# A change to a kernel

A Trainium2 kernel in raw Bass for eight cores. Each change is traced through the code before it is run; then its result is given, and at the end why.

## The inputs

From the reference program:

~~~python
D_MODEL = 2048
BATCH = 4
SEQ = 2048
DEPTH = 1
D_MIX = D_MODEL
ATTN_WIDTH = D_MIX // 2
GMLP_WIDTH = D_MIX - ATTN_WIDTH
ATTN_HEAD_DIM = 128
N_ATTN_HEADS = ATTN_WIDTH // ATTN_HEAD_DIM
DIFF_HALF = ATTN_HEAD_DIM // 2
ROPE_DIM = DIFF_HALF // 4
ROPE_THETA = 500000.0
N_GMLP_HEADS = 8
GMLP_HEAD_DIM = GMLP_WIDTH // N_GMLP_HEADS
CHUNK = 128
Q_BLOCK = 128
QK_WIDTH = N_ATTN_HEADS * 2 * DIFF_HALF
IN_WIDTH = 2 * QK_WIDTH + ATTN_WIDTH + 2 * GMLP_WIDTH
D_FF = 5632
CONV_WIDTH = 3
PLE_DIM = 256
EPS = 1e-6
kernel_name = "hybrid_diffattn_gmlp_convffn_encoder"
def setup_inputs(seed: int = 0) -> dict:
    key = jax.random.key(seed)
    ks = jax.random.split(key, 24)
    f32 = jnp.float32
    nrm = lambda k, shape, s: jax.random.normal(k, shape, f32) * s
    gain = lambda k, shape: 1.0 + 0.05 * jax.random.normal(k, shape, f32)
    L = DEPTH
    x = jax.random.normal(ks[0], (BATCH, SEQ, D_MODEL), f32)
    p = jax.random.normal(ks[1], (DEPTH, BATCH, SEQ, PLE_DIM), f32)
    positions = jnp.broadcast_to(jnp.arange(SEQ, dtype=jnp.int32), (BATCH, SEQ))
    return {
        "x": x,
        "p": p,
        "positions": positions,
        "g_mix": gain(ks[2], (L, D_MODEL)),
        "w_in": nrm(ks[3], (L, D_MODEL, IN_WIDTH), D_MODEL ** -0.5),
        "lambda_q1": nrm(ks[4], (L, DIFF_HALF), 0.1),
        "lambda_k1": nrm(ks[5], (L, DIFF_HALF), 0.1),
        "lambda_q2": nrm(ks[6], (L, DIFF_HALF), 0.1),
        "lambda_k2": nrm(ks[7], (L, DIFF_HALF), 0.1),
        "g_subln": gain(ks[8], (L, ATTN_HEAD_DIM)),
        "gmlp_ln_g": gain(ks[9], (L, GMLP_WIDTH)),
        "gmlp_ln_b": nrm(ks[10], (L, GMLP_WIDTH), 0.02),
        "w_spatial": nrm(ks[11], (L, N_GMLP_HEADS, CHUNK, CHUNK), CHUNK ** -0.5),
        "b_spatial": gain(ks[12], (L, N_GMLP_HEADS, CHUNK)),
        "w_out": nrm(ks[13], (L, D_MIX, D_MODEL), D_MIX ** -0.5),
        "g_ffn": gain(ks[14], (L, D_MODEL)),
        "w_up": nrm(ks[15], (L, D_MODEL, 2 * D_FF), D_MODEL ** -0.5),
        "conv_w": nrm(ks[16], (L, CONV_WIDTH, 2 * D_FF), CONV_WIDTH ** -0.5),
        "conv_b": nrm(ks[17], (L, 2 * D_FF), 0.02),
        "w_down": nrm(ks[18], (L, D_FF, D_MODEL), D_FF ** -0.5),
        "g_ple": gain(ks[19], (L, D_MODEL)),
        "w_ple_gate": nrm(ks[20], (L, D_MODEL, D_MODEL), D_MODEL ** -0.5),
        "w_ple_up": nrm(ks[21], (L, PLE_DIM, D_MODEL), PLE_DIM ** -0.5),
        "g_final": gain(ks[22], (D_MODEL,)),
    }
~~~

## The kernel

This version passes the check below. Parts that the changes do not touch are left out, as marked.

~~~python
import itertools
import math
import types
from contextlib import ExitStack
import numpy as np
import concourse.bass as bass
import concourse.mybir as mybir
from concourse.bass_utils import run_bass_kernel_spmd
F32 = mybir.dt.float32
BF16 = mybir.dt.bfloat16
I32 = mybir.dt.int32
AF = mybir.ActivationFunctionType
# ... lines 13 to 15 left out
S = 2048
NOWN = 1024
DFF = 5632
EPS = 1e-6
# ... lines 20 to 31 left out
class Reg:
    __slots__ = ("w", "r", "name")
    def __init__(self, name=""):
        self.w = None
        self.r = {}
        self.name = name
class DSem:
    def __init__(self, sem):
        self.sem = sem
        self.cnt = 0
class Eng:
    def __init__(self, name):
        self.name = name
        self.items = []
        self.sem = None
        self.cnt = 0
# ... lines 48 to 50 left out
class Plan:
    def __init__(self, sems):
        self.pool = list(sems)
# ... lines 54 to 57 left out
    def new_dsem(self):
        d = DSem(self.newsem())
        self.dsems.append(d)
        return d
    def _waits(self, e, reads, writes):
        deps = {}
        def add(tok):
            if tok is None:
                return
            sem, val = tok
            k = id(sem)
            if k in deps:
                if deps[k][1] < val:
                    deps[k] = (sem, val)
            else:
                deps[k] = (sem, val)
# ... lines 74 to 80 left out
        for k, (sem, val) in deps.items():
# ... lines 82 to 86 left out
            waits.append((sem, val))
# ... lines 88 to 97 left out
    def op(self, en, fn, reads=(), writes=(), inc=True):
        e = self.E[en]
        if e.sem is None or (e.cnt >= EPOCH and not e.pending):
            e.sem = self.newsem()
            e.owned.add(id(e.sem))
            e.cnt = 0
        waits = self._waits(e, reads, writes)
        tok = (e.sem, e.cnt + 1)
        e.items.append((waits, _freeze(fn), ("inc", e.sem) if inc else None))
        if inc:
            e.cnt += 1
            e.pending = False
        else:
            e.pending = True
        self._mark(tok, reads, writes)
    def dma(self, en, fn, dsem, reads=(), writes=(), after=()):
        e = self.E[en]
        waits = self._waits(e, reads, list(writes) + list(after))
        dsem.cnt += 16
        tok = (dsem.sem, dsem.cnt)
        e.items.append((waits, _freeze(fn), ("dma", dsem.sem)))
        self._mark(tok, reads, writes)
    def inherit(self, new, olds):
        for o in olds:
            for tok in ([o.w] if o.w else []) + list(o.r.values()):
                k = id(tok[0])
                if k not in new.r or new.r[k][1] < tok[1]:
                    new.r[k] = tok
    def barrier(self, engines=("pe", "act", "dve", "pool", "sp")):
        toks = []
        for n, e in self.E.items():
            assert not e.pending
            if e.sem is not None and e.cnt > 0:
                toks.append((e.sem, e.cnt))
        for d in self.dsems:
            if d.cnt > 0:
                toks.append((d.sem, d.cnt))
        for n in engines:
            e = self.E[n]
            waits = []
            for sem, val in toks:
                k = id(sem)
# ... lines 140 to 144 left out
                waits.append((sem, val))
            if waits:
                e.items.append((waits, None, None))
    def replay(self, en, eng):
        for waits, fn, post in self.E[en].items:
            for sem, val in waits:
                eng.wait_ge(sem, val)
# ... lines 152 to 157 left out
NB = 342
BLK = ((0, 342), (342, 342), (684, 342))
NT = 1026
def build_nc():
    nc = bass.Bass("TRN2", target_bir_lowering=False, dynamic_dma_scratch_size=4096)
    def din(name, shape, dt=F32):
        return nc.dram_tensor(name, list(shape), dt, kind="ExternalInput").ap()
    xo_d = din("xo", [2, 8, 128, 1024])
    xa_d = din("xa", [2, 8, 128, 1024])
    xh_d = din("xh", [2, 128, 1024])
# ... lines 168 to 182 left out
    wo_d = din("wo", [16, 128, 2048])
# ... lines 184 to 187 left out
    y_d = nc.dram_tensor("y", [16, 128, NOWN], F32, kind="ExternalOutput").ap()
    TOTAL = 225000 // 4
    with ExitStack() as es:
        big = es.enter_context(nc.sbuf_tensor("big", [128, TOTAL], F32))
        ps = es.enter_context(nc.psum_tensor("ps", [128, 8, 512], F32))
        sems = [es.enter_context(nc.semaphore("s%d" % i)) for i in range(100)]
        P = Plan(sems)
        off = [0]
        def carve(nbytes):
            o = off[0]
            off[0] += (nbytes + 31) // 32 * 32
            assert off[0] <= TOTAL * 4, off[0]
            return o
        def V(o, dt, *dims):
            n = 1
            for d_ in dims:
                n *= d_
            assert o % 4 == 0
            if dt == F32 or dt == I32:
                ap = big[:, o // 4:o // 4 + n]
                if dt == I32:
                    ap = ap.bitcast(I32)
            else:
                ap = big[:, o // 4:o // 4 + (n + 1) // 2].bitcast(BF16)
                if n % 2:
                    ap = ap[:, 0:n]
            if len(dims) == 2:
                ap = ap.rearrange("p (a b) -> p a b", a=dims[0])
            elif len(dims) == 3:
                ap = ap.rearrange("p (a b c) -> p a b c", a=dims[0], b=dims[1])
            return ap
        Z1 = carve(36864)
        Z2 = carve(32768)
        Z3 = carve(32768)
        Z5 = carve(32768)
        Z4 = carve(16640)
        Z6 = carve(16640)
        NW = 6
        ZW = carve(NW * 4096)
        ZT = carve(2 * 4128)
        ZR = carve(4128)
        ZRO = carve(4128)
# ... lines 230 to 235 stand in the diff
        lams = V(carve(32), F32, 8)
        neglam = lams[:, 4:5]
        wsTb = V(carve(2048), BF16, 8, 128)
        cw = V(carve(1408), F32, 88, 4)
        rtok = V(carve(96), F32, 24)
        stat = V(carve(512), F32, 128)
        ZQ = carve(1376)
        invf = V(carve(32), F32, 8)[:, 0:1]
        xga = V(Z1, BF16, 16, 1152)
        xgb = V(Z2, BF16, 16, 1024)
        kT = V(Z3, BF16, 8, 2048)
# ... lines 247 to 254 left out
        TC = V(ZT, F32, 1032)
        TS = V(ZT + 4128, F32, 1032)
        rown = V(ZR, F32, 1032)
        roth = V(ZRO, F32, 1024)
        KS = [V(ZS + i * 2080, BF16, 1040) for i in range(3)]
        KB = [V(ZS + i * 1040, BF16, 512) for i in range(6)]
        RT = [V(Z6 + 8256 + i * 2048, F32, 512) for i in range(4)]
        TO = [V(Z4 + i * 4096, F32, 1024) for i in range(2)]
        posi = V(Z4 + 8192, I32, NT)
        ang = V(Z4 + 12304, F32, NT)
        angk = V(Z6, F32, NT)
        angi = V(Z6 + 4128, I32, NT)
        gel = V(Z2, BF16, 9, 1024)
        biash = V(Z2 + 18432, F32, 8, 128)
        ut = [V(Z2 + 22528 + i * 4128, F32, 1032) for i in range(2)]
# ... lines 270 to 284 stand in the diff
        hg = V(Z5 - 64, BF16, 16, NT)
        ACT_O = [Z3 + i * 2048 for i in range(15)] + [Z4 + i * 2048 for i in range(16)]
        hf = [V(ZT + i * 4128, F32, 1032) for i in range(2)]
        ta = [V(ZR, F32, 1024), V(ZS, F32, 1024)]
        sgb = [V(ZS + 4096, BF16, 1024), V(ZE, BF16, 1024)]
        rffn = V(ZRO, F32, 1032)
        Rb = [Reg("bank%d" % i) for i in range(8)]
        R_c = Reg("const")
# ... lines 293 to 299 left out
        def pe(out, lhsT, rhs, start, stop, reads, writes, inc):
            P.op("pe", lambda e: e.matmul(out, lhsT=lhsT, rhs=rhs, start=start, stop=stop), reads=reads, writes=writes, inc=inc)
        def act(out, in_, func, reads, writes, **kw):
            P.op("act", lambda e: e.activation(out=out, in_=in_, func=func, **kw), reads=reads, writes=writes)
        def tt(out, a, b, op, reads, writes, en="dve"):
            P.op(en, lambda e: e.tensor_tensor(out=out, in0=a, in1=b, op=op), reads=reads, writes=writes)
        def stt(out, a, sc, b, op0, op1, reads, writes):
            P.op("dve", lambda e: e.scalar_tensor_tensor(out=out, in0=a, scalar=sc, in1=b, op0=op0, op1=op1), reads=reads, writes=writes)
        def tsc(out, a, s1, s2, op0, op1, reads, writes, en="dve"):
            if s2 is None:
                P.op(en, lambda e: e.tensor_scalar(out=out, in0=a, scalar1=s1, scalar2=None, op0=op0), reads=reads, writes=writes)
            else:
                P.op(en, lambda e: e.tensor_scalar(out=out, in0=a, scalar1=s1, scalar2=s2, op0=op0, op1=op1), reads=reads, writes=writes)
        def cpy(out, a, reads, writes, en="dve"):
            P.op(en, lambda e: e.tensor_copy(out=out, in_=a), reads=reads, writes=writes)
        WU = []
        def four(w, a, b):
            return [w[a, u] for u in range(4)] if b is None else [w[t] for t in range(a, b)]
# ... lines 318 to 325 stand in the diff
            gr.append((a0_, n_))
            a0_ += n_
        ffn_order = []
        for gi, (p0, npr) in enumerate(gr):
            ffn_order += [("up", gi, p) for p in range(p0 + (1 if gi else 0), p0 + npr)]
            if gi + 1 < len(gr):
                ffn_order.append(("up", gi + 1, gr[gi + 1][0]))
            ffn_order.append(("down", gi, 0))
        for kind, gi, p in ffn_order:
            if kind == "up":
                WU += [wup_d[p], wup_d[44 + p]]
            else:
# ... lines 338 to 343 stand in the diff
                self.once = once
                self.reg = Reg("w")
                self.ds = P.new_dsem()
        wfree = [Slot(ZW + i * 4096) for i in range(NW)]
        wlive = []
        wnext = [0]
        wuse = [0]
        def pump(limit=1000, reads=()):
            while wfree and wnext[0] < min(limit, len(WU)):
                sl = wfree.pop(0)
                src = WU[wnext[0]]
                wnext[0] += 1
                dst = V(sl.o, BF16, 2048) if len(src.shape) == 2 else V(sl.o, BF16, src.shape[1], 128)
                P.dma("pool", lambda e: e.dma_start(out=dst, in_=src), sl.ds, reads=reads, writes=[sl.reg])
                wlive.append(sl)
        def take(n=1):
            got = wlive[wuse[0]:wuse[0] + n]
            assert len(got) == n
            wuse[0] += n
# ... lines 363 to 373 stand in the diff
            P.dma(en, lambda e: e.dma_start(out=dst, in_=src), P.new_dsem(), writes=[cr[nm]], after=after)
        cload("gcols", gcols, gcols_d)
        DS_x = [P.new_dsem() for _ in range(4)]
        x_i = [0]
        sq_i = [0]
        R_XS = [Reg() for _ in range(4)]
        R_SQ = [Reg() for _ in range(2)]
        R_ACC = [Reg(), Reg()]
        R_xgb = [[Reg() for _ in range(16)] for _ in range(2)]
        R_xga = [[Reg() for _ in range(16)] for _ in range(3)]
        x_q = []
        def x_issue(src):
# ... lines 386 to 388 left out
            P.dma("sp", lambda e: e.dma_start(out=XS[s], in_=src), DS_x[s], writes=[R_XS[s]])
            x_q.append(s)
        def load_piece(c0, dst, R_dst, a, i):
# ... lines 392 to 395 left out
            tsc(dst[:, k1, c0:c0 + 512], xs[:, 1, :], gcols[:, 0, k1:k1 + 1], None, ALU.mult, None, [R_XS[s], cr["gcols"]],
# ... lines 397 to 399 left out
            else:
# ... lines 401 to 403 left out
                tt(ACC[a], ACC[a], SQ[q], ALU.add, [R_SQ[q]], [R_ACC[a]])
            if i == 7:
                tt(ACC[a][:, 0:512], ACC[a][:, 0:512], ACC[a][:, 512:1024], ALU.add, [], [R_ACC[a]])
        def load_halo(a, i):
# ... lines 408 to 415 left out
            P.op("dve", lambda e: e.tensor_reduce(out=dst, in_=SQ[q].rearrange("p (k n) -> p n k", k=8), axis=AX.X, op=ALU.add),
                 reads=[R_SQ[q]], writes=[R_ACC[a]])
            if i == 1:
                tt(ACC[a][:, 0:128], ACC[a][:, 0:128], ACC[a][:, 128:256], ALU.add, [], [R_ACC[a]])
                for k in range(1, 16):
                    R_xga[2][k] = R_xga[2][0]
        def lnexp(dst, R_dst):
            act(dst, dst, AF.Ln, [], [R_dst])
            act(dst, dst, AF.Exp, [], [R_dst], scale=-0.5)
        def rstd_bcast(acc, R_acc, n, dst, R_dst, b, scale=1.0 / D):
            pe(ps[:, b, 0:n], onesf, acc, True, True, [R_acc, R_c], [Rb[b]], True)
            tsc(dst, ps[:, b, 0:n], scale, EPS, ALU.mult, ALU.add, [Rb[b]], [R_dst])
            lnexp(dst, R_dst)
        def rstd_tok(acc, R_acc, ntile, t0, R_dst, b):
            for t in range(ntile):
                pe(ps[:, b, t:t + 1], acc[:, t * 128:(t + 1) * 128], onesf[:, 0:1], True, True, [R_acc, R_c], [Rb[b]], t == ntile - 1)
            dst = rtok[:, t0:t0 + ntile]
            tsc(dst, ps[:, b, 0:ntile], 1.0 / D, EPS, ALU.mult, ALU.add, [Rb[b]], [R_dst])
# ... lines 434 to 436 left out
        def lambdas():
            for i in range(2):
                tt(lamt[:, i, :], lamv[:, 2 * i, :], lamv[:, 2 * i + 1, :], ALU.mult, [cr["lamv"]], [R_lam])
                P.op("dve", lambda e: e.tensor_reduce(out=lams[:, i:i + 1], in_=lamt[:, i, :], axis=AX.X, op=ALU.add), writes=[R_lam])
            act(lams[:, 2:4], lams[:, 0:2], AF.Exp, [], [R_lam])
            tt(lams[:, 4:5], lams[:, 3:4], lams[:, 2:3], ALU.subtract, [], [R_lam])
            tsc(lams[:, 4:5], lams[:, 4:5], -0.2, None, ALU.add, None, [], [R_lam])
            tsc(gsubc, gsubc, 0.8, None, ALU.mult, None, [cr["gsub"]], [R_lam])
        def table_steps(which, n, tabs, rstd, R_r, R_t):
# ... lines 446 to 448 left out
            P.inherit(cr["pos"], R_XS + [R_ang])
            P.dma("sp", lambda e: e.dma_start(out=pi, in_=pos_d[which]), P.new_dsem(), writes=[cr["pos"]])
# ... lines 451 to 476 left out
        R_KS = [Reg() for _ in range(3)]
        DS_k = [P.new_dsem() for _ in range(3)]
# ... lines 479 to 482 left out
        def move(st, R_st, ds, pieces, n, dstT, R_list, col, after):
            rg = Reg()
            for d0, hh, s0, m in pieces:
                P.dma("sp", lambda e: e.dma_start(out=dstT[d0:d0 + m, hh, col:col + n], in_=st[s0:s0 + m, 0:n]), ds,
                      reads=[R_st], after=after)
                R_list[hh].append(rg)
            rg.w = (ds.sem, ds.cnt)
# ... lines 490 to 529 left out
        R_tca = [Reg()]
        R_kT = [[[] for _ in range(8)] for _ in range(2)]
# ... lines 532 to 534 left out
        DS_kb = [P.new_dsem() for _ in range(6)]
# ... lines 536 to 548 left out
        def k_mm(t, blk, b):
# ... lines 550 to 552 left out
            wt = V(kslots[t].o, BF16, 16, 128)
# ... lines 554 to 651 left out
        for _ in steps:
# ... lines 653 to 665 left out
        P.dma("sp", lambda e: e.dma_start(out=biash, in_=bsb_d), P.new_dsem(), writes=[R_bias])
        for r in R_KS:
            P.inherit(r, R_KB)
        TB = [(0, 1, 2), (3, 4, 5)]
# ... lines 670 to 693 left out
        TB = [(0, 1, 2), (3, 4, 5)]
        def b3(ap, m=NB):
            return ap[:, 0:3 * m].rearrange("p (a b) -> p a b", a=3)
        def gu_tile(t):
            (sl,) = take()
            wt = V(sl.o, BF16, 16, 128)
            bs = TB[t % 2]
# ... lines 701 to 722 left out
        tsc(mr, bnmv[:, :, 1], EPS, None, ALU.add, None, [], [R_bn])
        lnexp(mr, R_bn)
        R_RQ = [R_ut[0], R_ut[1], Reg(), Reg()]
        vn_work = list(range(9))
        def vn_hook():
            for t in vn_work[:2]:
                P.op("dve", lambda e: e.tensor_scalar(out=gel[:, t, :], in0=gel[:, t, :], scalar1=bnmv[:, t, 0:1], scalar2=mr[:, t:t + 1],
                                                      op0=ALU.subtract, op1=ALU.mult), reads=[R_bn], writes=[R_gel[t]])
            del vn_work[:2]
        RQ = [ut[0], ut[1], V(ZRO + 640, F32, 342), V(ZRO + 640 + 1376, F32, 342)]
        for r in (R_RQ[2], R_RQ[3]):
            P.inherit(r, R_roth)
        R_qb = [[Reg() for _ in range(3)] for _ in range(8)]
        sp_i = [0]
        def spatial_mm():
# ... lines 738 to 745 left out
            stt(sx.rearrange("p (a b) -> p a b", a=4), ps[:, b, :].rearrange("p (a b) -> p a b", a=4), lncols[:, 0, hh:hh + 1],
                biash[:, hh, :].unsqueeze(1).broadcast_to([128, 4, 128]), ALU.mult, ALU.add, [Rb[b], R_bias, cr["lncols"]], [R_sx])
# ... lines 748 to 752 left out
        def q_mm(t):
            (sl0[t],) = take()
            wt = V(sl0[t].o, BF16, 16, 128)
            bs = TB[t % 2]
            for bi, (x0, m) in enumerate(BLK):
                for kc in range(16):
                    pe(ps[:, bs[bi], 0:m], wt[:, kc, :], xga[:, kc, x0:x0 + m], kc == 0, kc == 15, [sl0[t].reg] + xra(x0, m, kc),
                       [Rb[bs[bi]]], kc == 15)
# ... lines 761 to 764 left out
        pa, ra = ps[:, 0:3, 0:NB], [Rb[0], Rb[1], Rb[2]]
        pb, rb = ps[:, 3:6, 0:NB], [Rb[3], Rb[4], Rb[5]]
        tt(b3(ut[0]), pa, b3(TC), ALU.mult, ra + R_tca, [R_ut[0]])
        tt(b3(ut[1]), pa, b3(TS), ALU.mult, ra + R_tca, [R_ut[1]])
        for bi, (x0, m) in enumerate(BLK):
            for which, (tab, base, s, op) in enumerate(((TS, 0, s1, ALU.subtract), (TC, 1, s2, ALU.add))):
                tmp, R_tmp = RQ[2 + which], R_RQ[2 + which]
                tt(tmp, ps[:, 3 + bi, 0:NB], tab[:, x0:x0 + m], ALU.mult, [Rb[3 + bi]] + R_tca, [R_tmp])
                if which == 0:
                    tt(KS[s][:, x0:x0 + m], ut[0][:, x0:x0 + m], tmp, ALU.subtract, [R_ut[0], R_tmp], [R_KS[s]])
                else:
                    tt(KS[s][:, x0:x0 + m], tmp, ut[1][:, x0:x0 + m], ALU.add, [R_ut[1], R_tmp], [R_KS[s]])
        move(KS[s1], R_KS[s1], DS_k[s1], rope_pieces(0), NT, qT, R_qm, 0, oldx)
        move(KS[s2], R_KS[s2], DS_k[s2], rope_pieces(1), NT, qT, R_qm, 0, oldx)
        for t in range(2, 8):
            q_mm(t)
            s = kslot()
            bs = TB[t % 2]
            tt(b3(KS[s]), ps[:, bs[0]:bs[0] + 3, 0:NB], b3(rown), ALU.mult, [Rb[i] for i in bs] + R_rown, [R_KS[s]])
            move(KS[s], R_KS[s], DS_k[s], rest_pieces(t - 2), NT, qT, R_qm, 0, oldx)
# ... lines 785 to 787 left out
        def spatial_halo():
            for hh in range(8):
                pe(ps[:, 7, 2 * hh:2 * hh + 2], gel[:, 8, hh * 128:(hh + 1) * 128], wsTb[:, hh, 0:2], True, True, [R_gel[8], cr["wsT"]], [Rb[7]],
                   hh == 7)
            hx = ut[0][:, 0:16].rearrange("p (a b) -> p a b", a=8)
            tt(hx, ps[:, 7, 0:16].rearrange("p (a b) -> p a b", a=8), lncols[:, 0, :].unsqueeze(2).broadcast_to([128, 8, 2]), ALU.mult,
               [Rb[7], cr["lncols"]], [R_ut[0]])
            tt(hx, hx, biash[:, :, 0:2], ALU.add, [R_bias], [R_ut[0]])
            tt(mixG[:, :, 1024:1026], mixG[:, :, 1024:1026], hx, ALU.mult, [R_ut[0]], R_u)
        R_h = [[Reg() for _ in range(3)] for _ in range(16)]
        oldh = R_xga[0] + R_xga[1] + R_xga[2] + oldb + R_gel + R_ut + [R_bias]
        DS_h = [P.new_dsem() for _ in range(8)]
        DS_hh = P.new_dsem()
        src_h = [[xa_d[bk, i].rearrange("p (a b) -> p a b", a=2) for i in range(8)] for bk in range(2)]
        def h_first(i, gate):
            P.dma("sp", lambda e: e.dma_start(out=h[:, 2 * i:2 * i + 2, 0:512], in_=src_h[0][i]), DS_h[i], after=gate + oldh)
            P.dma("sp", lambda e: e.dma_start(out=h[:, 2 * i:2 * i + 2, 512:684], in_=src_h[1][i][:, :, 0:172]), DS_h[i], after=oldh)
            for j in (2 * i, 2 * i + 1):
                for b in range(2):
                    R_h[j][b].w = (DS_h[i].sem, DS_h[i].cnt)
        def h_last(i, gate, after=()):
            P.dma("sp", lambda e: e.dma_start(out=h[:, 2 * i:2 * i + 2, 684:1024], in_=src_h[1][i][:, :, 172:512]), DS_h[i],
                  reads=[R_h[2 * i][0]], after=gate + list(after) + oldh)
            for j in (2 * i, 2 * i + 1):
                R_h[j][2].w = (DS_h[i].sem, DS_h[i].cnt)
        def h_tail(after):
            for i in range(2):
                src = xh_d[i].rearrange("p (a b) -> p a b", a=8)[:, :, 0:2]
# ... lines 816 to 838 stand in the diff
        units = [(b, hh) for b in range(3) for hh in range(8)]
        LAG = 2
        for i in range(2):
            P.op("dve", lambda e: e.memset(qz[i], 0.0), writes=[R_qz[i]])
        def q_pad(u):
            b, hh = units[u]
            for c in range(2):
                cpy(qz[u % 2][64 * c:64 * c + 64, c, :], qT[64 * c:64 * c + 64, hh, b * NB:(b + 1) * NB], R_qm[hh] + [R_qb[hh][b]],
                    [R_qz[u % 2]])
        q_pad(0)
        def emit_qk(k):
            u, kt = k // 16, k % 16
            b, hh = units[u]
            s = k % 2
# ... lines 853 to 859 stand in the diff
            (b, hh), kt = units[k // 16], k % 16
            p = k % NP
# ... lines 862 to 895 stand in the diff
            tt(OO, XO[:, 0, :], LA[:, 0, :], ALU.mult, [R_XO, R_la], [R_oo])
# ... lines 897 to 906 stand in the diff
            else:
                act(RM, RM, AF.Exp, [], [R_rm], scale=-0.5)
        def post_out(u):
            b, hh = units[u]
            stt(mixA[:, hh, b * NB:(b + 1) * NB], OO, gsubc, RM, ALU.mult, ALU.mult, [R_oo, R_rm, R_lam], [R_qb[hh][b]])
        later_sq = []
        def flush_sq(n=100):
            while later_sq and n > 0:
                later_sq.pop(0)()
                n -= 1
        def add_sq(b, j, hd):
            ha = hacc[:, b * NB:(b + 1) * NB]
            if j == 0:
                act(ha, hd, AF.Square, [R_h[j][b]], [R_hacc[b]])
            else:
                act(hsq, hd, AF.Square, [R_h[j][b]], [R_hsq])
                tt(ha, ha, hsq, ALU.add, [R_hsq], [R_hacc[b]])
        def wout_gen(b, ob, late=None):
            for j in range(16):
                (sl,) = take()
                wt = V(sl.o, BF16, 16, 128)
                bk = ob[j % len(ob)]
                for n_, kc in enumerate(list(range(8, 16)) + list(range(8))):
                    src = mixA if kc < 8 else mixG
                    rr = [R_qb[kc][b]] if kc < 8 else [R_u[kc - 8]]
                    pe(ps[:, bk, 0:NB], wt[:, kc, :], src[:, kc % 8, b * NB:(b + 1) * NB], n_ == 0, n_ == 15, [sl.reg] + rr, [Rb[bk]],
                       n_ == 15)
                    if n_ == 15:
                        release([sl])
                        hd = h[:, j, b * NB:(b + 1) * NB]
                        tt(hd, hd, ps[:, bk, 0:NB], ALU.add, [Rb[bk]], [R_h[j][b]])
                        if late is not None:
                            late(j, hd)
                        else:
                            later_sq.append(lambda b=b, j=j, hd=hd: add_sq(b, j, hd))
                    yield 1
        def fill(gen, n):
            for _ in range(n):
                if next(gen, None) is None:
                    break
# ... lines 947 to 967 stand in the diff
                elif not sp_done[0]:
                    spatial_halo()
                    sp_done[0] = True
# ... lines 971 to 988 stand in the diff
                if 1 <= u <= 4:
                    h_first(u - 1, gate)
# ... lines 991 to 1013 stand in the diff
        for r in R_hg:
            P.inherit(r, oldk)
        hacc2 = LA[:, 1, :]
        hq = [RM, LA[:, 0, :]]
        R_r0, R_r1 = Reg(), Reg()
        R_hq = [R_rm, R_r0]
# ... lines 1020 to 1038 stand in the diff
                rr = [R_qb[kc][2]] if kc < 8 else [R_u[kc - 8]]
                pe(ps[:, bk, 0:NB], wt[:, kc, :], src[:, kc % 8, 2 * NB:NT], n_ == 0, n_ == 15, [sl.reg] + rr, [Rb[bk]], n_ in (14, 15))
            if n1 == 16:
                release([sl])
# ... lines 1043 to 1081 stand in the diff
                pe(ps[:, bk, 0:NB], onesf, acc, True, True, [Ra, R_c], [Rb[bk]], True)
                tsc(rffn[:, b * NB:(b + 1) * NB], ps[:, bk, 0:NB], 1.0 / D, EPS, ALU.mult, ALU.add, [Rb[bk]], [R_rf])
            lnexp(rffn[:, 0:NT], R_rf)
        R_hf = [Reg(), Reg()]
        R_ta = [Reg(), Reg()]
        R_sg = [Reg(), Reg()]
        R_act = [Reg() for _ in range(31)]
        actb = [V(o, BF16, 1024) for o in ACT_O]
        for r in R_hf:
            P.inherit(r, R_P)
        P.inherit(R_ta[0], [R_rm, R_r0, R_r1])
        P.inherit(R_ta[1], [R_XO, R_oo] + R_P)
        P.inherit(R_sg[0], [R_XO, R_oo] + R_P)
        for i in range(31):
            P.inherit(R_act[i], oldk + wonce if i < 15 else [r for l in R_qb for r in l] + [r for l in R_qm for r in l] + R_u)
# ... lines 1097 to 1099 left out
            P.op("pool", lambda e: e.memset(hf[i][:, 0:1], 0.0), writes=[R_hf[i]])
        first_tile = [True]
        def up_pair(p):
            slot = p % 31
            for sel in range(2):
                (sl,) = take()
                wt = V(sl.o, BF16, 16, 128)
                blk = sel * 44 + p
                s = f_i[0] % 2
# ... lines 1109 to 1117 stand in the diff
                    ffn_rstd()
                    P.inherit(R_sg[1], R_hacc)
                tt(hf[s][:, 1:1 + NT].rearrange("p (a b) -> p a b", a=3), ps[:, bs[0]:bs[0] + 3, 0:NB], b3(rffn), ALU.mult,
                   [Rb[i] for i in bs] + [R_rf], [R_hf[s]])
                act(ta[s], hf[s][:, 1:1025], AF.Identity, [R_hf[s], cr["cw"]], [R_ta[s]], scale=cw[:, blk, 1:2], bias=cw[:, blk, 3:4])
                stt(ta[s], hf[s][:, 0:1024], cw[:, blk, 0:1], ta[s], ALU.mult, ALU.add, [R_hf[s], cr["cw"]], [R_ta[s]])
                stt(ta[s], hf[s][:, 2:1026], cw[:, blk, 2:3], ta[s], ALU.mult, ALU.add, [R_hf[s], cr["cw"]], [R_ta[s]])
                if sel == 0:
                    act(sgb[p % 2], ta[s], AF.Silu, [R_ta[s]], [R_sg[p % 2]])
                else:
                    tt(actb[slot], ta[s], sgb[p % 2], ALU.mult, [R_ta[s], R_sg[p % 2]], [R_act[slot]])
        PB = [(6, 7), (0, 1), (2, 3), (4, 5)]
        R_xp = [Reg() for _ in range(16)]
        xp = V(Z5, BF16, 16, 1024)
        sqb = hf
        sq2 = [V(ZT, F32, 1024), V(ZT + 4128, F32, 1024)]
# ... lines 1134 to 1136 left out
        def sumsq(j):
            hd = h[:, j, 0:1024]
            if j == 0:
                act(hac3, hd, AF.Square, [R_h[j][0]], [R_ta[0]])
            else:
                act(sq2[j % 2], hd, AF.Square, [R_h[j][0]], [R_hf[j % 2]])
                tt(hac3, hac3, sq2[j % 2], ALU.add, [R_hf[j % 2]], [R_ta[0]])
        def down(gi, last):
            p0, npr = gr[gi]
            if last:
                for r in R_xp:
                    P.inherit(r, R_hg)
            for j in range(16):
                (sl,) = take()
                wt = V(sl.o, BF16, npr, 128)
                bs = PB[dn_i[0] % 4]
                dn_i[0] += 1
                for i in range(npr):
                    slot = (p0 + i) % 31
                    for bk in range(2):
                        pe(ps[:, bs[bk], :], wt[:, i, :], actb[slot][:, bk * 512:(bk + 1) * 512], i == 0, i == npr - 1,
                           [sl.reg, R_act[slot]], [Rb[bs[bk]]], i == npr - 1)
                release([sl])
                tt(h2(j), h2(j), ps[:, bs[0]:bs[0] + 2, :], ALU.add, [Rb[bs[0]], Rb[bs[1]]], [R_h[j][0], R_h[j][1], R_h[j][2]])
                if last:
                    act(xp[:, j, :], h[:, j, 0:1024], AF.Copy, [R_h[j][0], cr["gcols"]], [R_xp[j]], scale=gcols[:, 2, j:j + 1])
# ... lines 1163 to 1167 left out
        for kind, gi, p in ffn_order:
            if kind == "up":
                up_pair(p)
                if done_dn[0] == 2:
                    ups_after[0] += 1
                    if ups_after[0] == 4:
                        cload("pT", pTb, pT_d, "pool", after=R_act[15:31])
                        cload("wpu", wpu, wpu_d, "pool", after=R_act[15:31])
# ... lines 1176 to 1179 left out
        R_gt = [Reg() for _ in range(4)]
        for r in R_gt:
            P.inherit(r, R_act[15:31])
        for i in range(8):
            sl = Slot(Z3 + i * 4096)
            P.inherit(sl.reg, R_act[0:15] + R_hg)
            wfree.append(sl)
        for i in range(2):
            sl = Slot(Z4 + 20480 + i * 4096)
            P.inherit(sl.reg, R_act[15:31])
            wfree.append(sl)
        pump()
        wgs = take(16)
        def blk_rstd(bk, b):
            c0 = bk * 512
            pe(ps[:, b, :], onesf, hac3[:, c0:c0 + 512], True, True, [R_hc[bk], R_c], [Rb[b]], True)
# ... lines 1196 to 1201 left out
        for bk in range(2):
# ... lines 1203 to 1216 left out
        DS_y = [P.new_dsem() for _ in range(4)]
# ... lines 1218 to 1248 left out
        for bk in range(2):
            c0 = bk * 512
            for j in range(16):
                wt = V(wgs[j].o, BF16, 16, 128)
# ... lines 1253 to 1280 left out
        for n_, e_ in P.E.items():
            assert not e_.pending, n_
        with nc.Block() as block:
            @block.tensor
            def _(eng):
                P.replay("pe", eng)
            @block.scalar
            def _(eng):
                P.replay("act", eng)
            @block.vector
            def _(eng):
                P.replay("dve", eng)
            @block.gpsimd
            def _(eng):
                P.replay("pool", eng)
            @block.sync
            def _(eng):
                P.replay("sp", eng)
    return nc
def make_in_maps(inp):
# ... lines 1301 to 1328 left out
    bs = sq("b_spatial")
# ... lines 1330 to 1368 left out
~~~

## The check

Each version is built for the chip and then run in the instruction-level simulator with its race detector on. The run must end, and the outputs must be finite and agree with the reference within bounds. A version can fail by a data race, a semaphore race, a deadlock, NaN or inf, wrong values, a read of memory that it has not written, or a refusal by the build. The simulator fills memory that was never written with NaN and refuses most reads of bytes that still belong to an earlier tile.

## Change 1, to the kernel above

~~~diff
--- before.py
+++ after.py
@@ -230,6 +230,7 @@
         ZS = carve(3 * 2080)
         onesf = V(carve(512), F32, 128)
         onesb = V(carve(256), BF16, 128)
+        selw = [V(carve(256), BF16, 128) for _ in range(2)]
         gcols = V(carve(256), F32, 4, 16)
         lncols = V(carve(64), F32, 2, 8)
         gsubc = V(carve(32), F32, 8)[:, 0:1]
@@ -270,15 +271,16 @@
         to = Z5 + 16384
         lamv = V(to + 160, F32, 4, 64)
         lamt = V(to + 1184, F32, 2, 64)
-        Pb = [V(o, BF16, 2, NB) for o in [ZT + i * 1368 for i in range(6)] + [ZS + 4104]]
+        ZH = [Z1 + 4104 * j + 2736 for j in range(8)]
+        Pb = [V(o, BF16, 2, NB) for o in [ZT + i * 1368 for i in range(6)] + [ZS + 4104] + ZH[0:5]]
         NP = len(Pb)
         XO = V(ZS, F32, 2, NB)
         OO = V(ZS + 2736, F32, NB)
         qz = [V(o, BF16, 2, NB) for o in (ZRO + 2052, carve(1376))]
         R0, R1, RM = [V(ZR + i * 1368, F32, NB) for i in range(3)]
         LA = V(ZR, F32, 2, NB)
-        S3 = [V(ZRO + i * 684, BF16, NB) for i in range(3)]
-        RS = RM
+        S3 = [[V(ZRO + i * 684, BF16, NB) for i in range(3)], [V(o, BF16, NB) for o in (ZH[5], ZH[5] + 684, ZH[6])]]
+        RS = V(ZH[7], F32, NB)
         hsq = V(ZQ, F32, NB)
         h = V(Z1, F32, 16, NT)
         ZE = Z1 + 65664
@@ -318,8 +320,9 @@
         WU += four(wk_d, 2, 8) + four(wv_d, 0, None) + four(wk_d, 0, 2) + four(wv_d, 1, None)
         WU += four(wu_d, 0, 4) + four(wgv_d, 0, None) + four(wu_d, 4, 8) + four(wgv_d, 1, None)
         WU += [wq_d[t] for t in range(8)]
-        for _ in range(3):
+        for _ in range(2):
             WU += [wo_d[t] for t in range(16)]
+        WU += [wo_d[t] for t in list(range(8, 16)) + list(range(8))]
         gr = []
         a0_ = 0
         for n_ in GROUPS:
@@ -338,6 +341,7 @@
                 p0, npr = gr[gi]
                 WU += [wdn_d[j, :, p0:p0 + npr, :] for j in range(16)]
         WU += [wg_d[t] for t in range(16)]
+        W_LAST = 8 + 8 + 16 + 8 + 32
         class Slot:
             def __init__(self, o, once=False):
                 self.o = o
@@ -363,11 +367,15 @@
             return got
         def release(sls):
             for sl in sls:
-                if not sl.once:
+                if not (sl.once and wuse[0] > W_LAST):
                     wfree.append(sl)
             pump()
         P.op("dve", lambda e: e.memset(onesf, 1.0), writes=[R_c])
         P.op("dve", lambda e: e.memset(onesb, 1.0), writes=[R_c])
+        P.op("dve", lambda e: e.memset(selw[0], 0.0), writes=[R_c])
+        P.op("dve", lambda e: e.memset(selw[1], 0.0), writes=[R_c])
+        for g in range(4):
+            P.op("dve", lambda e: e.memset(selw[g % 2][32 * g:32 * g + 32, :], 1.0 / 32), writes=[R_c])
         cr = {}
         def cload(nm, dst, src, en="sp", after=()):
             cr[nm] = Reg(nm)
@@ -816,23 +824,18 @@
                 P.dma("sp", lambda e: e.dma_start(out=h[:, 8 * i:8 * i + 8, 1024:1026], in_=src), DS_hh, after=list(after) + oldh)
             for j in range(16):
                 R_h[j][2].r = {0: (DS_hh.sem, DS_hh.cnt)}
-        SM = h[:, 0, 684:1026]
-        LB = [h[:, 1, 684:1026], h[:, 2, 684:1026]]
-        R_sm, R_la, R_lb, R_yb = Reg(), Reg(), Reg(), Reg()
-        DS_l, DS_yb = P.new_dsem(), P.new_dsem()
-        for r in (R_sm, R_lb):
-            P.inherit(r, oldh)
         R_P = [Reg() for _ in range(NP)]
         for r in R_P:
-            P.inherit(r, R_tca + R_KS)
+            P.inherit(r, R_tca + R_KS + oldh)
         R_XO, R_oo, R_qz = Reg(), Reg(), [Reg(), Reg()]
         for r in [R_XO, R_oo]:
             P.inherit(r, R_KS)
-        R_s3, R_rm, R_hsq = [Reg() for _ in range(3)]
-        R_rs = R_rm
+        R_s3, R_rs, R_la, R_rm, R_hsq = [Reg(), Reg()], Reg(), Reg(), Reg(), Reg()
+        P.inherit(R_rs, oldh)
+        P.inherit(R_s3[1], oldh)
         for r in (R_la, R_rm):
             P.inherit(r, R_rown)
-        for r in [R_s3] + R_qz:
+        for r in [R_s3[0]] + R_qz:
             P.inherit(r, [R_bn] + R_roth + R_RQ[2:])
         hacc = V(ZE, F32, 684)
         R_hacc = [Reg(), Reg()]
@@ -853,7 +856,7 @@
             rq = R_kT[0][hh] if kt < 8 else R_kT[1][hh]
             for c in range(2):
                 pe(ps[:, 2 * s + c, 0:NB], kT[:, hh, kt * 128:(kt + 1) * 128], qz[u % 2][:, c, :], True, True,
-                   (rq if kt in (0, 8) else []) + [R_qz[u % 2]], [Rb[2 * s + c]], c == 1)
+                   rq + [R_qz[u % 2]], [Rb[2 * s + c]], c == 1)
             p = k % NP
             act(Pb[p], ps[:, 2 * s:2 * s + 2, 0:NB], AF.Exp, [Rb[2 * s], Rb[2 * s + 1]], [R_P[p]], scale=0.125)
         def emit_av(k):
@@ -862,34 +865,27 @@
             for c in range(2):
                 pe(ps[:, 4 + c, 0:NB], Vt[:, kt, hh * 128:(hh + 1) * 128], Pb[p][:, c, :], kt == 0, kt == 15,
                    [R_P[p], R_V[kt][hh // 4]], [Rb[4 + c]], c == 1)
-            if kt % 4 == 3:
-                for w in range(8):
+            if kt % 8 == 7:
+                for w in range(16):
                     g = w % 4
-                    pp = (k - 3 + w // 2) % NP
-                    pe(ps[32 * g:32 * g + 32, 6, 0:NB], onesb[:, 0:32], Pb[pp][:, w % 2, :], kt == 3 and w < 4, kt == 15 and w >= 4,
-                       [R_P[pp], R_c], [Rb[6]], w == 7)
+                    pp = (k - 7 + w // 2) % NP
+                    pe(ps[32 * g:32 * g + 32, 6, 0:NB], onesb[:, 0:32], Pb[pp][:, w % 2, :], kt == 7 and w < 4, kt == 15 and w >= 12,
+                       [R_P[pp], R_c], [Rb[6]], w == 15)
             if kt == 15:
                 cpy(XO, ps[:, 4:6, 0:NB], [Rb[4], Rb[5]], [R_XO])
-                cpy(SM, ps[:, 6, 0:NB], [Rb[6]], [R_sm])
-                yb = y_d[0, 4 * (k // 16 % 2):4 * (k // 16 % 2) + 4, 0:NB]
-                P.dma("sp", lambda e: e.dma_start(out=yb, in_=h[0:128:32, 0, 684:1026]), DS_yb, reads=[R_sm], writes=[R_yb])
-                P.dma("sp", lambda e: e.dma_start(out=LA, in_=yb[0:2, :].partition_broadcast(128)), DS_l, reads=[R_yb], writes=[R_la])
-                P.dma("sp", lambda e: e.dma_start(out=h[:, 1:3, 684:1026], in_=yb[2:4, :].partition_broadcast(128)), DS_l, reads=[R_yb],
-                      writes=[R_lb])
-                R_la.w = R_lb.w = (DS_l.sem, DS_l.cnt)
-        def split3(src, rr):
-            cpy(S3[0], src, rr, [R_s3])
-            tt(RS, src, S3[0], ALU.subtract, rr + [R_s3], [R_rs])
-            cpy(S3[1], RS, [R_rs], [R_s3])
-            tt(S3[2], RS, S3[1], ALU.subtract, [R_rs], [R_s3])
-        def sum3(w):
-            for i in range(3):
-                pe(ps[:, 7, 0:NB], w, S3[i], i == 0, i == 2, [R_s3, R_c], [Rb[7]], i == 2)
-        def post_add(u):
-            for c in range(2):
-                tt(LA[:, c, :], LA[:, c, :], LB[c], ALU.add, [R_lb], [R_la])
-        def post_ln(u):
-            act(LA, LA, AF.Ln, [], [R_la])
+                split3(ps[:, 6, 0:NB], [Rb[6]], 0)
+        def split3(src, rr, i):
+            S, Rs = S3[i], R_s3[i]
+            cpy(S[0], src, rr, [Rs])
+            tt(RS, src, S[0], ALU.subtract, rr + [Rs], [R_rs])
+            cpy(S[1], RS, [R_rs], [Rs])
+            tt(S[2], RS, S[1], ALU.subtract, [R_rs], [Rs])
+        def sum3(w, i):
+            for n in range(3):
+                pe(ps[:, 6, 0:NB], w, S3[i][n], n == 0, n == 2, [R_s3[i], R_c], [Rb[6]], n == 2)
+        def post_ln(u, c):
+            sum3(selw[c], 0)
+            act(LA[:, c, :], ps[:, 6, 0:NB], AF.Ln, [Rb[6]], [R_la])
         def post_exp(u):
             act(LA, LA, AF.Exp, [], [R_la], scale=-1.0)
         def post_o(u):
@@ -897,10 +893,10 @@
             stt(LA[:, 1, :], XO[:, 1, :], neglam, LA[:, 1, :], ALU.mult, ALU.mult, [R_XO, R_lam], [R_la])
             tt(OO, OO, LA[:, 1, :], ALU.add, [R_la], [R_oo])
             tt(RM, OO, OO, ALU.mult, [R_oo], [R_rm])
-            split3(RM, [R_rm])
+            split3(RM, [R_rm], 1)
         def post_b(u):
-            sum3(onesb)
-            tsc(RM, ps[:, 7, 0:NB], 1.0 / 128, EPS, ALU.mult, ALU.add, [Rb[7]], [R_rm])
+            sum3(onesb, 1)
+            tsc(RM, ps[:, 6, 0:NB], 1.0 / 128, EPS, ALU.mult, ALU.add, [Rb[6]], [R_rm])
         def post_rs(u, i):
             if i == 0:
                 act(RM, RM, AF.Ln, [], [R_rm])
@@ -947,21 +943,22 @@
         sp_done = [False]
         wonce = []
         gen = itertools.chain(wout_gen(0, [7]), wout_gen(1, [7]))
-        FILL = [0, 0, 3, 2, 2, 2, 2, 2, 3, 2, 2, 2, 2, 3, 3, 2]
+        FILL = [1, 1, 1, 1, 2, 1, 1, 1, 1, 1, 1, 2, 1, 1, 0, 0]
         nstep = 16 * 24
         for k in range(nstep + LAG):
             u, st = k // 16, k % 16
-            if u == 23 and st == 0:
-                for i in range(7):
-                    sl = Slot(Z3 + i * 4096, True)
-                    P.inherit(sl.reg, R_kT[0][i] + R_kT[1][i])
-                    wfree.append(sl)
-                    wonce.append(sl.reg)
+            if u >= 17 and st == 0:
+                i = u - 17
+                sl = Slot(Z3 + i * 4096, True)
+                P.inherit(sl.reg, R_kT[0][i] + R_kT[1][i])
+                wfree.append(sl)
+                wonce.append(sl.reg)
                 pump()
             if k < nstep:
                 emit_qk(k)
-            nf = FILL[st] if 9 <= u < 24 else 0
-            fill(gen, nf - nf // 2)
+            fl = 9 <= u < 24
+            if fl:
+                fill(gen, FILL[2 * st % 16])
             if u < 9 and st in (3, 8, 12):
                 if sp_i[0] < 16:
                     spatial_mm()
@@ -971,18 +968,17 @@
                     for r in R_hacc:
                         P.inherit(r, R_ut)
             ka = k - LAG
-            if u >= 2 and st == 1:
-                post_b(u - 2)
             if ka >= 0 and ka % 16 != 0:
                 if ka % 16 == 1:
                     emit_av(ka - 1)
                 emit_av(ka)
-            fill(gen, nf // 2)
+            if fl:
+                fill(gen, FILL[2 * st % 16 + 1])
             if u >= 24:
                 continue
             if u < 23 and st == 9:
                 q_pad(u + 1)
-            if st in (12, 14):
+            if st in (2, 12):
                 flush_sq(1)
             gate = [R_P[k % NP]]
             if st == 6:
@@ -991,23 +987,25 @@
                 elif 7 <= u <= 8:
                     h_first(2 * u - 10, gate)
                     h_first(2 * u - 9, gate)
-                elif 10 <= u < 16:
-                    h_last(u - 8, gate)
+                elif 10 <= u < 14:
+                    h_last(u - 6, gate)
             if u >= 1:
-                if st == 8:
-                    post_add(u - 1)
+                if st == 5:
+                    post_ln(u - 1, 0)
+                if st == 7:
+                    post_ln(u - 1, 1)
                 if st == 10:
-                    post_ln(u - 1)
-                if st == 11:
                     post_exp(u - 1)
                 if st == 11:
                     post_o(u - 1)
             if u >= 2:
                 if st == 3:
+                    post_b(u - 2)
+                if st == 6:
                     post_rs(u - 2, 0)
-                if st == 4:
+                if st == 8:
                     post_rs(u - 2, 1)
-                if st == 5:
+                if st == 9:
                     post_out(u - 2)
         oldk = [r for l in (R_kT[0] + R_kT[1]) for r in l] + [r for l in R_V for r in l]
         R_hg = [Reg() for _ in range(16)]
@@ -1020,19 +1018,20 @@
         def hg_copy(j):
             act(hg[:, j, 0:2 * NB], h[:, j, 0:2 * NB], AF.Copy, [R_h[j][0], R_h[j][1], cr["gcols"]], [R_hg[j]], scale=gcols[:, 1, j:j + 1])
         def late(j, hd):
-            if j == 0:
+            if j == OJ[0]:
                 act(hacc2, hd, AF.Square, [R_h[j][2]], [R_r1])
             else:
                 act(hq[j % 2], hd, AF.Square, [R_h[j][2]], [R_hq[j % 2]])
                 tt(hacc2, hacc2, hq[j % 2], ALU.add, [R_hq[j % 2]], [R_r1])
             act(hg[:, j, 2 * NB:NT], hd, AF.Copy, [R_h[j][2], cr["gcols"]], [R_hg[j]], scale=gcols[:, 1, j:j + 1])
         lsl = {}
-        def wl(j, n0, n1):
+        def wl(m, n0, n1):
+            j = OJ[m]
             if n0 == 0:
-                (lsl[j],) = take()
-            sl = lsl[j]
+                (lsl[m],) = take()
+            sl = lsl[m]
             wt = V(sl.o, BF16, 16, 128)
-            bk = j % 6
+            bk = m % 6
             for n_ in range(n0, n1):
                 kc = (n_ + 8) % 16
                 src = mixA if kc < 8 else mixG
@@ -1043,39 +1042,44 @@
                 hd = h[:, j, 2 * NB:NT]
                 tt(hd, hd, ps[:, bk, 0:NB], ALU.add, [Rb[bk]], [R_h[j][2]])
                 late(j, hd)
+        OJ = list(range(8, 16)) + list(range(8))
+        fill(gen, 10)
+        post_b(22)
         post_rs(22, 0)
         post_rs(22, 1)
         post_out(22)
+        fill(gen, 8)
+        post_ln(23, 0)
+        fill(gen, 8)
+        post_ln(23, 1)
         fill(gen, 1000)
-        post_add(23)
-        for i in range(2):
-            h_last(i, [], [R_sm, R_lb])
-        h_tail([R_sm, R_lb])
-        post_ln(23)
+        for i in range(4):
+            h_last(i, [], R_P + [R_rs, R_s3[1]])
+        h_tail(R_P + [R_rs, R_s3[1]])
         post_exp(23)
         post_o(23)
         flush_sq()
-        for j in range(8):
+        for j in OJ[:6]:
             hg_copy(j)
-        for j in range(4):
-            wl(j, 0, 15)
+        for n in range(4):
+            wl(n, 0, 15)
         post_b(23)
         post_rs(23, 0)
         post_rs(23, 1)
         post_out(23)
         for r in (R_r0, R_r1):
             P.inherit(r, [R_la])
-        for j in range(8, 16):
+        for j in OJ[6:]:
             hg_copy(j)
-        for j in range(4, 6):
-            wl(j, 0, 15)
-        for j in range(6):
-            wl(j, 15, 16)
-        for j in range(6, 16):
-            wl(j, 0, 16)
+        for n in range(4, 6):
+            wl(n, 0, 15)
+        for n in range(6):
+            wl(n, 15, 16)
+        for n in range(6, 16):
+            wl(n, 0, 16)
         R_rf = Reg("rffn")
         def ffn_rstd():
-            P.inherit(R_rf, [R_s3] + R_qz)
+            P.inherit(R_rf, [R_s3[0]] + R_qz)
             for b in range(3):
                 acc, Ra = (hacc[:, b * NB:(b + 1) * NB], R_hacc[b]) if b < 2 else (hacc2, R_r1)
                 bk = 6 + b % 2
@@ -1109,9 +1113,9 @@
                 f_i[0] += 1
                 bs = TB[s]
                 for bi, (x0, m) in enumerate(BLK):
-                    for kc in range(16):
-                        pe(ps[:, bs[bi], 0:m], wt[:, kc, :], hg[:, kc, x0:x0 + m], kc == 0, kc == 15, [sl.reg, R_hg[kc]], [Rb[bs[bi]]],
-                           kc == 15)
+                    for n_, kc in enumerate(OJ):
+                        pe(ps[:, bs[bi], 0:m], wt[:, kc, :], hg[:, kc, x0:x0 + m], n_ == 0, n_ == 15, [sl.reg, R_hg[kc]], [Rb[bs[bi]]],
+                           n_ == 15)
                 release([sl])
                 if first_tile[0]:
                     first_tile[0] = False
~~~

### Trace

1. The hunks in diff order.
 - `selw`: two bf16 [128,128] tiles, 512 B more.
 - `Pb` goes from 7 to 12 buffers, with 5 in `ZH[0:5]`. `S3[1]` sits in `ZH[5]`, `ZH[5]+684` and `ZH[6]`; `RS` sits in `ZH[7]`.
 - The third pass over `wo_d` runs in order 8..15, 0..7.
 - `W_LAST` and `release` change reuse of `once` slots. `selw` gets memsets.
 - `SM`, `LB` and the DRAM round trip go; new Regs `R_s3[0/1]` and `R_rs` inherit.
 - `emit_qk` reads `rq` at every kt.
 - `emit_av` sums in bank 6 every 8 kt and calls `split3`; `sum3` moves from bank 7 to bank 6; `post_ln` takes a component.
 - `FILL`, slot handover, post-step positions and `h_last` indices change.
 - The tail runs in `OJ` order, with four `h_last` calls and a new `after` list. `ffn_rstd` inherits `R_s3[0]`. `up_pair` contracts in `OJ` order.

2. Does `selw` select correctly? With `g = w % 4`, quadrants 0 and 2 get c=0, and 1 and 3 get c=1. `selw[g % 2][32 * g:32 * g + 32, :]` gets 1/32 in matching rows; 32 equal rows times 1/32, over two quadrants, give the whole denominator. Starts 0/32/64/96 are quadrant starts, and 1/32 is exact in bf16. Sound.

3. Where are the `ZH` bytes? `h = V(Z1, F32, 16, NT)` has 4104 B rows, and column 684 is byte 2736. So `ZH[j]` is h[:, j, 684:1026], 1368 B, ending at the row's end. A `Pb` is 2·342·2 = 1368 B; `RS` is 342·4 = 1368 B. The last ends at 4104·7+4104 = 32832, below the 36864 of Z1. These bytes held `xga`; `P.inherit(r, R_tca + R_KS + oldh)` and the inherits of `R_rs` and `R_s3[1]` carry the q matmuls' tokens. Entry into the area is ordered.

4. Are `Pb` slots reused too early? `emit_av(7)` reads k=0..7 when qk 9 is the newest. Slot 0 is rewritten by qk 12, later in emission, with `R_P` tracked. At kt=15 the reads are 8..15 with qk 17 newest; slot 8 is rewritten at k=20. Closed by `pp = (k - 7 + w // 2) % NP`.

5. Does bank 6 interleave two groups? av for kt=7 is emitted at st=9, kt=15 at the next st=1, followed by `split3`. The `sum3` calls fall at st 3, 5 and 7. The first four matmuls of a sum have start in four different quadrants, which the Trainium skill's PSUM page calls independent zero regions. `Rb[6]` orders evacuation. No overlap.

6. Slots: WU up to the second `wo` pass is 16+16+8+32 = 72, equal to `W_LAST`. Slot i opens at u=17+i, st=0, after unit 16+i has emitted its last qk; `rq + [R_qz[u % 2]]` now records all reads. At wuse=72 at most 14 loads are ahead, so index 85 or so, inside the third pass (72..87). `wonce` feeds `R_act`. That hunk holds.

7. Fill against `post_out`: is mixA written before the fill reads it? At u=9 the fill sums per st are 2, 2, 3, 2, 2, 3, 2, cumulatively 16 at st=6. The sixteenth matmul of j=0 is n_=15, kc=7, reading mixA[:, 7, 0:342]. Unit 7 is (0,7), and its `post_out(u - 2)` now stands at u=9, st=9. Earlier it stood at st=5, and the old FILL reached n_=15 at st=8. So j=0 of block 0 consumes the old contents. `q_pad` reads qT with `R_qb[hh][b]`, which suggests qT and mixA share bytes and that old contents are q; the definition is left out. The same recurs for block 1 at u=17. `R_qb` makes the later write wait for the read, so this is ordered but the number is wrong: a finite error in feature block 0.

8. `h_last(u - 6)` for u=10..13 gives i=4..7, rows 8..15, outside `ZH`. Rows 0..7 remain for the tail.

9. Tail order: `h_last(i, [], R_P + [R_rs, R_s3[1]])` for i=0..3, `h_tail(...)`, `post_exp(23)`, `post_o(23)`. The DMA for i=2 writes h rows 4,5 columns 684:1024, and for i=3 rows 6,7. Question: are `RS` and `S3[1]` finished by then? `post_o(23)` ends in `split3(RM, [R_rm], 1)`, which writes `S3[1]` (ZH[5], ZH[6]: rows 5 and 6) and `RS` (ZH[7]: row 7), all after the DMAs in emission. `post_b(23)` then reads `S3[1]` through `sum3(onesb, 1)`.

10. Does any token order the DMA before those DVE writes? `dma` computes waits from `list(writes) + list(after)`, but calls `self._mark(tok, reads, writes)`: `after` Regs receive no token. `h_last` passes only `reads=[R_h[2 * i][0]]`, then sets `R_h[j][2].w`. The DVE instructions in `split3` depend on `R_rm`, `R_s3[1]` and `R_rs`, none of which knows `DS_h`. The chain before them, `post_exp` on LA and products on XO, LA and OO, never names `R_h[j][2]`. No earlier DVE wait can cover these counts: `fill(gen, 1000)` is emitted before these DMAs and `flush_sq()` after `post_o`. The first wait on `R_h[j][2]` comes in `wl(..., 15, 16)`, later still.

11. So the SP DMA into rows 5 to 7 and the DVE writes into the same bytes are unordered. The PE reads of `S3[1]` are likewise unordered with the DMA. `h_tail` adds columns 1024:1026 of the same rows, with the same gap. The old code kept S3 in ZRO and RS in RM, and its SM and LB in rows 0 to 2 were already consumed, so its two late loads met no later scratch write. Even a lucky order damages something: either scratch overwrites the loaded residual, or the load overwrites the scratch.

12. Remaining places: the `OJ` loop in `wl` takes weights 8..15, 0..7, matching WU. `late` starts `hacc2` at `OJ[0]`, and the hg contraction uses all sixteen kc. These agree.

13. Ranking: step 7 predicts wrong numbers, seen only on comparison. Steps 9 to 11 predict a conflict on every schedule, because no semaphore separates the accesses and the race detector is on; it would be reported during the run, before outputs are compared. The forecast is a data race on h rows 5 to 7, columns 684 onward, between the last `h_last` loads and `split3` of unit 23.

Verdict before the run: it fails with a data race (chance of passing: 3 in 100).

### Result

The version failed with a data race.

~~~text
RaceCondition: Single-core race (core 0)
WRITE(big) without proper synchronization with prior op WRITE(big) that updates s64 to 48, but this WRITE only waited on s64 >= 32. The prior op is SDMA packets on HWDGE queue of SP (qSPDynamicHW) engines 0,1,2,3,4,5,6,7,8,9,10,11,12,13,14,15 (#325 on engine 0).
Prior Instruction I-19312 :  SP DMACopy out=[dt.float32@big_set+4788:[[56250, 128], [1026, 2], [1, 340]]] in=[dt.float32@xa_set+1310892:[[512, 256], [1, 1], [1, 340]]] queue=qSPDynamicHW mode=Copy oob_is_err=True cce_op=AluOpType.bypass single_packet=False ant_dge_precooked=False  update:S[s64]+=16
Current Instruction I-16722 : DVE TensorCopy out=[dt.bfloat16@big_set+11628:[[112500, 128], [1, 342]]] in=[dt.float32@big_set+51004:[[56250, 128], [1, 342]]]  update:S[s93]++1
~~~

## Trying a fix

Steps 9 to 11 found it. I-19312 is `h_last(2)`, raising s64 from 32 to 48; I-16722 is the first copy of unit 23's `split3` into `ZH[5]`. The loads of rows 4 to 7 and `h_tail` must follow `post_b(23)`, the scratch's last reader.

~~~diff
--- before.py
+++ after.py
@@ -948,5 +948,5 @@
         for k in range(nstep + LAG):
             u, st = k // 16, k % 16
-            if u >= 17 and st == 0:
+            if 17 <= u < 24 and st == 0:
                 i = u - 17
                 sl = Slot(Z3 + i * 4096, True)
@@ -1002,9 +1002,8 @@
                 if st == 3:
                     post_b(u - 2)
-                if st == 6:
+                if st == 4:
                     post_rs(u - 2, 0)
-                if st == 8:
+                if st == 5:
                     post_rs(u - 2, 1)
-                if st == 9:
                     post_out(u - 2)
         oldk = [r for l in (R_kT[0] + R_kT[1]) for r in l] + [r for l in R_V for r in l]
@@ -1054,7 +1053,6 @@
         post_ln(23, 1)
         fill(gen, 1000)
-        for i in range(4):
-            h_last(i, [], R_P + [R_rs, R_s3[1]])
-        h_tail(R_P + [R_rs, R_s3[1]])
+        for i in range(2):
+            h_last(i, [], R_P)
         post_exp(23)
         post_o(23)
@@ -1065,4 +1063,7 @@
             wl(n, 0, 15)
         post_b(23)
+        for i in range(2, 4):
+            h_last(i, [], R_P + [R_rs, R_s3[1]])
+        h_tail(R_P + [R_rs, R_s3[1]])
         post_rs(23, 0)
         post_rs(23, 1)
~~~

The moved loads wait for the last uses recorded in `R_s3[1]` and `R_rs`, before any use of `R_h[j][2]`. Two hidden faults are mended too. `post_out` at st 5 precedes step 7's fill at st 6. The slot opened at u=24 would end at `Z5`, under the first 64 bytes of `hg`, and hold a weight that `wl` reads after `hg_copy(0)`; seven slots leave those bytes free. The remaining risk is left-out code. Chance of passing: 84 in 100.

The patched version passed the check.

The run confirms the patch as a whole; no run tested the slot or the `post_out` hunk alone, and the patched version was not run on a chip. It cures the reported fault. "and `h_tail` must follow" is too wide: its transfer for `i` = 1 writes rows 8 to 15 only and is now held back needlessly. The moved loads' overlap with `post_o(23)` and the change's later `post_rs` and `post_out` positions are given up.

## Why change 1 failed

Rule, from the code: `dma` waits for the Regs in `after`, but `self._mark(tok, reads, writes)` leaves its token only on those in `reads` or `writes`. `h_last` sets `R_h[j][2].w` by hand besides, and the scratch copy does not name that Reg. Before the change, the scratch of `split3`, `S3` and `RS`, lay in `ZRO` and `RM`, outside rows 5 to 7. A chip could be harmed: the Trainium skill's overview page calls unsynchronised access to the same memory a real hazard.

The trace in hindsight. The forecast was right; steps 9 to 11 decided it, and the message confirms row 5, the copy and the missing wait; it does not report rows 6 and 7. One sentence of step 11 is false: "Even a lucky order damages something". A load that lands after the reads of `S3[1]` in `post_b(23)` damages nothing, and that is the order the patched version enforces. Step 6 is false: "That hunk holds." At k = 384, u = 24, `u >= 17` opens slot 7, ending at Z3 + 32768 = Z5, while `hg = V(Z5 - 64, ...)` starts 64 bytes lower; `R_hg` inherits `oldk`, not `wonce`, so `hg_copy(0)` and that slot's weights are unordered (not run alone). The patched version's `17 <= u < 24` drops that slot. Step 7's count stands: 16 fills by st 6, `post_out(7)` at st 9. The patched version puts `post_out` at st 5, ahead of that fill; the numeric effect of the old place was not run, and "finite" rested on left-out lines.

To carry over. When scratch is moved into bytes that a late DMA will fill, check that the DMA is emitted after the last scratch access and waits for it, because here a Reg in `after` delays the DMA but does not delay later users of that Reg. When a loop that opens slots gains a trip, add up where the last slot ends against the next buffer's start.
